# A change to a kernel

A Trainium2 kernel in Tile. Each change is traced through the code before it is run; then its result is given, and at the end why.

## The inputs

From the reference program:

~~~python
D_MODEL = 1024
BATCH = 1
SEQ = 256
DEPTH = 1
GRID_W = 64
CTX_LEN = 256
N_HEADS = 6
QK_NOPE_DIM = 128
QK_ROPE_DIM = 64
V_HEAD_DIM = 128
Q_LORA_RANK = 384
KV_LORA_RANK = 256
MLA_WIDTH = N_HEADS * V_HEAD_DIM
FOURIER_GROUPS = 4
FOURIER_GROUP_DIM = 64
FOURIER_WIDTH = FOURIER_GROUPS * FOURIER_GROUP_DIM
MIX_WIDTH = MLA_WIDTH + FOURIER_WIDTH
IN_PROJ_WIDTH = FOURIER_WIDTH + Q_LORA_RANK + KV_LORA_RANK + QK_ROPE_DIM
ROPE_BASE = 10000.0
Q_BLOCK = 128
N_EXPERTS = 32
TOP_K = 4
D_FF = 1024
SWIGLU_LIMIT = 7.0
SWIGLU_ALPHA = 1.702
EXPERT_BLOCK = 128
RMS_EPS = 1e-6
N_MOD = 6
D_A = D_MODEL // 2
GMLP_GROUPS = 4
GMLP_CHUNK = 128
D_B = D_MODEL // 2
CONV_WIDTH = 31
HEAD_DIM = 64
N_HEADS_2 = D_MODEL // 128
D_C = N_HEADS_2 * HEAD_DIM
MOBA_BLOCK = 256
MOBA_TOPK = 3
Q_CHUNK = 128
N_BRANCH = 3
D_BRANCH = 512
W_IN_COLS = 3 * D_A + 3 * D_B + 4 * D_C + N_BRANCH * D_MODEL
ALPHA = (2 * DEPTH) ** 0.25
BETA = (8 * DEPTH) ** -0.25
LN_EPS = 1e-5
DEPTH_3 = 2
N_MOD_3 = 9
def setup_inputs(seed=0):
    out = dict(first_inputs(seed))
    for name, value in second_inputs(seed + 1).items():
        if name != "x":
            out[name + "_2"] = value
    for name, value in third_inputs(seed + 2).items():
        if name != "x":
            out[name + "_3"] = value
    return out
def setup_inputs(seed=0):
    import zlib
    import numpy as np
    out = dict(_drawn_inputs(seed))
    spreads = {}
    factors = {'norm_ffn_post': 2.742,
     'norm_q_lat': 6.343,
     'b_gate': 8.0,
     'b_up': 8.0,
     'b_down': 8.0,
     'mod_b_3': 5.453,
     'norm_g_3': 3.539,
     'pool_scale_3': 6.277,
     'diff_lambda_3': 8.0,
     'diff_subln_g_3': 7.573}
    for name, (base, spread) in spreads.items():
        noise = np.random.default_rng([zlib.crc32(name.encode()), seed]).standard_normal(out[name].shape)
        drawn = base * np.exp(spread * noise) if base else spread * noise
        out[name] = jnp.asarray(drawn.astype(out[name].dtype))
    for name, factor in factors.items():
        out[name] = (out[name] * factor).astype(out[name].dtype)
    return out
~~~

## The kernel

This version passes the check below. Parts that the changes do not touch are left out, as marked.

~~~python
import math
from contextlib import ExitStack, contextmanager
import numpy as np
import concourse.bass as bass
import concourse.tile as tile
from concourse import mybir
F32 = mybir.dt.float32
F32R = mybir.dt.float32r
I32 = mybir.dt.int32
U32 = mybir.dt.uint32
AF = mybir.ActivationFunctionType
OP = mybir.AluOpType
# ... lines 13 to 15 left out
T = 256
D = 1024
KD = 8
NE = 32
# ... lines 20 to 119 left out
def emit(ctx, tc, A, out, dumps=None, upto=99):
    nc = tc.nc
    pe, act, dve, pool, sp = nc.tensor, nc.scalar, nc.vector, nc.gpsimd, nc.sync
    persist = ctx.enter_context(tc.tile_pool(name="persist", bufs=1))
    def pool_of(stack, name):
        return stack.enter_context(tc.tile_pool(name=name, bufs=1, reuse_waits="tile"))
    banks = {}
    def psum_use(stack, mm, ac, md):
        banks["pool"] = stack.enter_context(tc.tile_pool(name="psum", bufs=1, space=PSUM, reuse_waits="tile"))
# ... lines 129 to 131 left out
    def mm_tile(name="mm"):
        return bank("mm", name)
    def ac_tile(name="ac"):
        return bank("ac", name)
# ... lines 136 to 142 left out
    conA_pool_stack = ExitStack()
# ... lines 144 to 159 left out
    def router_constants():
        for n in ("sel", "strict", "iota32", "iota64"):
# ... lines 162 to 178 left out
    def token_sums(ps, k, last, ap, n):
        for i in range(n // 128):
            pe.matmul(ps[:, i:i + 1], ap[:, i * 128:(i + 1) * 128], ones[:, 0:1], start=k == 0 and i == 0,
                      stop=last, skip_group_check=True)
    def token_rows(ps, small, n):
        for i in range(n // 128):
            pe.transpose(ps[:, i * 128:(i + 1) * 128], small[:, i:i + 1].to_broadcast([128, 128]), ident)
        return ps[:, :n]
    def rms_rstd(tp, xs, dim, n, eps=eps6, sqtag=None, sqbufs=1, tile=None, keep=None):
        ps = (tile or mm_tile)("nps")
        for k, ap in enumerate(xs):
            if n == T:
                sq = persist.tile([128, n], F32, name="sq", bufs=2)
            else:
                sq = tp.tile([128, n], F32, name="sq", tag=sqtag, bufs=sqbufs)
            act.activation(sq, ap, AF.Square)
            token_sums(ps, k, k == len(xs) - 1, sq, n)
# ... lines 196 to 198 left out
        act.activation(sm[:, 0:n // 128], ps[:, :n // 128], AF.Sqrt, bias=eps, scale=1.0 / dim)
# ... lines 200 to 206 left out
    def transpose(dst, src):
        pe.transpose(dst, src, ident)
    ringA = persist_ring = ctx.enter_context(tc.tile_pool(name="ringA", bufs=1))
# ... lines 210 to 216 left out
        p, tag, bufs = ring["pat"][ring["n"] % len(ring["pat"])]
# ... lines 218 to 226 left out
    def krows(W, k0, nk):
        return W[k0 * 128:(k0 + nk) * 128, :].rearrange("(k p) n -> p k n", p=128)
    def split(dst_hi, dst_lo, src):
        act.activation(dst_hi, src, AF.Copy)
        dve.tensor_tensor(dst_lo, src, dst_hi.bitcast(F32), op=OP.subtract)
    def mm3(ps, w, xx, start, stop, **kw):
        (whi, wlo), (xhi, xlo) = w, xx
        pe.matmul(ps, whi, xhi, start=start, stop=False, **kw)
        pe.matmul(ps, whi, xlo, start=False, stop=False, **kw)
        return pe.matmul(ps, wlo, xhi, start=False, stop=stop, **kw)
    def v3(ps):
        return ps.rearrange("p (a t) -> p a t", t=T)
    class ModVec:
        def __init__(self, tp, W, c0, ng, cst, bias, dst, nvec, bank, dv=()):
# ... lines 241 to 252 left out
        def step(self):
# ... lines 254 to 258 left out
            elif self.acc is None:
# ... lines 260 to 271 left out
        def finish(self):
            rows = 32 * self.ng
            sb = persist.tile([128, 512], F32, name="modsb", tag="modsb")
            act.activation(sb[:rows], self.ps[:rows], AF.Copy)
            pt = self.bank("modpt")
            for b in range(4):
                pe.transpose(pt[:, b * rows:(b + 1) * rows], sb[:rows, b * 128:(b + 1) * 128], ident[:rows, :rows])
            v = pt[:, :4 * rows].rearrange("p (b j i) -> p j b i", b=4, i=32)
            for i in range(self.nvec):
                dve.tensor_tensor(self.dst(i).rearrange("p (j b) -> p j b", b=4), v[:, :, :, i],
                                  self.bias.rearrange("p (j b) -> p j b", b=4), op=OP.add)
    def phase1():
        with ExitStack() as st:
            p1 = pool_of(st, "p1")
            p1b = pool_of(st, "p1b")
            ssx = persist.tile([128, 2], F32, name="ssx")
            ring_use((p1b, "rawp", 1))
# ... lines 289 to 301 left out
            rs = [rms_rstd(p1, [src[:, k, :] for k in range(KD)], D, T, tile=ac_tile, keep=keep)
                  for src, keep in ((x, ssx), (xc, None))]
            rsb = p1.tile([128, 2, T], F32, name="rsb", tag="kvl")
            for i in range(2):
                act.activation(rsb[:, i], rs[i], AF.Copy)
# ... lines 307 to 319 left out
            def wsplit(src, w, name="w"):
                hl = [p1b.tile([128, 1536], F32R, name=n, tag=n, bufs=2) for n in ("whi", "wlo")]
                k, c = src.shape[1], src.shape[2]
# ... lines 323 to 326 left out
            kvps = [ac_tile("kv0"), ac_tile("kv1")]
            krps, ups = ac_tile("krp"), mm_tile("up")
            qps = [mm_tile("q0"), mm_tile("q1")]
            for c in range(4):
                for kk in range(2):
                    w = wsplit(win[c][:, kk:kk + 1, :], 1024)
                    for t in w:
                        act.activation(t[:, :, 960:], t[:, :, 896:960].bitcast(F32), AF.Copy)
                    k = 2 * c + kk
                    for s, src in ((1, xc), (0, x)):
# ... lines 337 to 339 left out
                        act.activation(hi, t, AF.Identity, bias=mod1[:, s, k:k + 1])
# ... lines 341 to 347 left out
                    mm3(krps, wc(896, 128), h2, f, l)
                    for i in range(2):
                        mm3(kvps[i], wc(640 + 128 * i, 128), h2, f, l)
                    for i in range(3):
                        mm3(qps[i // 2][:, (i % 2) * T:(i % 2) * T + T], wc(256 + 128 * i, 128), hx,
                            f and i % 2 == 0, l, skip_group_check=True)
                    for i in range(2):
                        ht = [t[:, 128 * i:128 * i + 128] for t in hx]
                        mm3(ups[:, i * T:(i + 1) * T], ht, wc(0, 256), f and i == 0, l, skip_group_check=True)
# ... lines 357 to 362 left out
            for i in range(2):
                act.activation(kvl[:, i, :], kvps[i], AF.Copy)
            for i in range(3):
                dve.tensor_copy(ql[:, i, :], qps[i // 2][:, (i % 2) * T:(i % 2) * T + T])
            dve.tensor_copy(kr, v3(krps))
            act.activation(u, v3(ups), AF.Copy)
            kvh = hl_tiles([2, 512])
            qlh = [p1.tile([128, 3, T], F32R, name=n, tag=n) for n in ("qlhi", "qllo")]
            r = rms_rstd(p1b, [kvl[:, i] for i in range(2)], 256, 512, sqtag="ysq", sqbufs=2)
# ... lines 372 to 378 left out
            def rotate(dst, src_sb):
                ps = mm_tile()
# ... lines 381 to 395 left out
            for h in range(6):
                ps = ac_tile("kn")
                for k in range(2):
                    mm3(ps, (wkv[k][0][:, 0, h * 256:h * 256 + 128], wkv[k][1][:, 0, h * 256:h * 256 + 128]),
                        (kvh[0][:, k], kvh[1][:, k]), k == 0, k == 1)
                act.activation(kn[:, h, :], ps, AF.Copy)
            for i in range(4):
                for g in range(2):
                    ps = ac_tile("v")
                    for k in range(2):
# ... lines 406 to 408 left out
                        mm3(ps[:, :384].rearrange("p (h c) -> p h c", h=3), xt, w, k == 0, k == 1)
                    if g:
                        act.activation(vv[:, i, g * 384:(g + 1) * 384], ps[:, :384], AF.Copy)
                    else:
                        dve.tensor_copy(vv[:, i, g * 384:(g + 1) * 384], ps[:, :384])
            for j in range(3):
                w = wsplit(wqr[j], 384)
                ps = mm_tile("qn")
                for i in range(2):
                    for k in range(3):
                        mm3(ps[:, i * T:(i + 1) * T], [t[:, k, 192 * i:192 * i + 128] for t in w],
                            [t[:, k, :] for t in qlh], k == 0, k == 2)
                act.activation(qn[:, 2 * j:2 * j + 2, :], v3(ps), AF.Copy, scale=sc)
                wr = [p1.tile([128, 3, 128], F32R, name=n, tag=n) for n in ("wrhi", "wrlo")]
                for t, d in zip(w, wr):
                    for i in range(2):
                        act.activation(d[:, :, 64 * i:64 * i + 64], t[:, :, 192 * i + 128:192 * i + 192].bitcast(F32),
                                       AF.Copy)
                ps = mm_tile("qr")
                for k in range(3):
                    mm3(ps[:, :T], [t[:, k, :] for t in wr], [t[:, k, :] for t in qlh], k == 0, k == 2)
                qr = p1.tile([128, T], F32, name="qr", bufs=2)
                act.activation(qr, ps[:, :T], AF.Copy, scale=sc)
# ... lines 432 to 439 left out
            mix = hl_tiles([KD, T])
            def four():
                ab = p1.tile([128, 2, 2, T], F32, name="ab", tag="kvl")
                for f in range(2):
                    ps = ac_tile("f1")
# ... lines 445 to 449 left out
                    act.activation(ab[:, f].rearrange("p v t -> p (v t)"), ps, AF.Copy)
                    ps = ac_tile("f2")
# ... lines 452 to 454 left out
                    act.activation(fr, ps[:, :T], AF.Copy)
                    ps = ac_tile("f3")
                    pe.matmul(ps[:, :T], wf[:, f, :], fr, start=True, stop=True)
                    split(mix[0][:, 6 + f, :], mix[1][:, 6 + f, :], ps[:, :T])
            def scores(h):
                b = 64 * (h % 2)
                out = []
                for i in range(2):
                    ps = mm_tile("S")
# ... lines 464 to 466 left out
                    out.append(ps)
                return out
            S = scores(0)
            for h in range(6):
                PT = p1.tile([128, 4, T], F32, name="PT", bufs=2)
                cur, S = S, scores(h + 1) if h < 5 else None
                for i in range(2):
# ... lines 474 to 477 left out
                    act.activation(P, ps, AF.Exp, bias=sm[:, 0:1], accum_out=sm[:, 2:3])
                    dve.reciprocal(sm[:, 3:4], sm[:, 2:3])
                    dve.tensor_scalar(P, P, sm[:, 3:4], None, op0=OP.mult)
                    pt = ac_tile("pt")
                    for k in range(4):
                        transpose(pt[:, k * 128:(k + 1) * 128], P[:, k * 128:(k + 1) * 128])
                    act.activation(PT[:, :, i * 128:(i + 1) * 128], pt.rearrange("p (k q) -> p k q", k=4), AF.Copy)
                ps = ac_tile("av")
                for k in range(4):
                    pe.matmul(ps[:, :T], vv[:, k, h * 128:(h + 1) * 128], PT[:, k, :], start=k == 0, stop=k == 3)
                split(mix[0][:, h, :], mix[1][:, h, :], ps[:, :T])
                if h == 0:
                    four()
            gp = vtile(8)
            dve.tensor_tensor(gp, mod1[:, 0, 16:24], V("norm_attn_post"), op=OP.mult)
            wst = persist.tile([128, KD, 3], F32, name="wst1")
            dve.memset(wst[:, :, 0], 1.0)
            dve.tensor_tensor(wst[:, :, 1], gp, gp, op=OP.mult)
            dve.tensor_copy(wst[:, :, 2], gp)
            router_constants()
            G = vtile(8)
            dve.scalar_tensor_tensor(G, mod1[:, 0, 32:40], 1.0, V("norm_ffn_pre"), op0=OP.add, op1=OP.mult)
            shift = mod1[:, 0, 24:32]
            wr = V("w_router").rearrange("p (k e) -> p k e", e=NE)
            gw, sw = [persist.tile([128, KD, NE], F32, name=n, tag="sq", bufs=2) for n in ("gw", "sw")]
            dve.tensor_tensor(sw, wr, shift[:, :, None].to_broadcast([128, KD, NE]), op=OP.mult)
            rr = persist.tile([128, 512], F32, name="rr", tag="modsb")
            rowc = rr[:, T:T + 2 * NE].rearrange("p (a e) -> p a e", a=2)
            dve.tensor_reduce(rowc[:, 0, :], sw.rearrange("p k e -> p e k"), axis=AX.X, op=OP.add)
            cps = ac_tile("rowc")
            pe.matmul(cps[:, :NE], ones, rowc[:, 0, :], start=True, stop=True)
            dve.tensor_tensor(rowc[:, 1, :], cps[:, :NE], con["b_r"], op=OP.add)
# ... lines 510 to 523 stand in the diff
                if k < KD:
                    c = 128 * (k % 2)
                    ws.append(wsplit(wor[k // 2][:, :, c:c + 128], 128))
# ... lines 527 to 556 stand in the diff
            act.activation(r, v[:, :, 0], AF.Sqrt, bias=eps6, scale=1.0 / D)
            dve.reciprocal(r, r)
            token_rows(rps[:, 0:T], r, T)
            act.activation(rr[:, :T], rps[:, :T], AF.Copy)
            dve.tensor_tensor(bb, v[:, :, 2], r, op=OP.mult)
            dve.scalar_tensor_tensor(bb, bb, 2.0, ssx, op0=OP.mult, op1=OP.add)
            dve.tensor_tensor(cc, v[:, :, 1], r, op=OP.mult)
            dve.tensor_tensor(cc, cc, r, op=OP.mult)
            dve.tensor_tensor(cc, cc, bb, op=OP.add)
            act.activation(r2, cc, AF.Sqrt, bias=eps6, scale=1.0 / D)
# ... lines 567 to 569 left out
            return wo, gp, rr, r2, gw, rowc[:, 1, :], G, shift
    wtiles = {}
    nload = [0]
    def load_upto(n):
        while nload[0] < min(n, 12 * NE):
            e, j = divmod(nload[0], 12)
            W = ("w_gate", "w_up", "w_down")[j // 4]
            wtiles.setdefault(e, [[], [], []])[j // 4].append(load(krows(A[W][e], 2 * (j % 4), 2), 2, 1024))
            nload[0] += 1
    def moe(wo, gp, rr, r2, gw, rowc, G, shift):
        with ExitStack() as st:
            ringB = pool_of(st, "ringB")
            b = [(ringB, "rawb", RB)] * RB
            ring["pat"] = ring["pat"][:NA] + b[NB:] + ring["pat"][NA:] + b[:NB]
            p = pool_of(st, "pm")
            braw = p.tile([128, 3, 512], F32, name="braw", tag="xg")
            sp.dma_start(braw, A["bexp"].rearrange("p (m n) -> p m n", n=512))
            load_upto(NSLOT)
# ... lines 588 to 611 stand in the diff
            dump("x1", x)
            def lows(n):
                for lo, pt, r, hi in pts[n:n + 2]:
# ... lines 615 to 623 stand in the diff
            lg = p.tile([128, 2, 32], F32, name="lgs")
            for i in range(2):
                dve.scalar_tensor_tensor(lg[:, i, :], lps[:, i * 32:(i + 1) * 32], r2[:, i:i + 1], rowc,
                                         op0=OP.mult, op1=OP.add)
            zero = p.tile([128, 512], F32R, name="zero", tag="g")
            pool.memset(zero.bitcast(F32), 0.0)
            m8 = p.tile([128, 2, 8], F32, name="m8")
            i8 = p.tile([128, 2, 8], U32, name="i8")
# ... lines 632 to 642 left out
            for i in range(2):
                dve.tensor_tensor(oh[:, i], con["iota32"][:, None, :].to_broadcast([128, 4, 32]),
                                  f8[:, i, 0:4, None].to_broadcast([128, 4, 32]), op=OP.is_equal)
                lsl = dve.tensor_reduce(sl[:, i, :], oh[:, i].rearrange("p j e -> p e j"), axis=AX.X, op=OP.add)
            rps = ac_tile("rk")
            pe.matmul(rps[:, 0:64], con["strict"], sl.rearrange("p i e -> p (i e)"), start=True, stop=False,
                      skip_group_check=True)
            pe.matmul(rps[:, 32:96].rearrange("p (i e) -> p i e", i=2), ones,
                      sl[:, 0:1, :].to_broadcast([128, 2, 32]), start=False, stop=False, skip_group_check=True)
            pe.matmul(rps[:, 64:96], ones, sl[:, 1, :], start=False, stop=True, skip_group_check=True)
            with tc.issue_after(lsl.ins):
# ... lines 654 to 659 left out
            def gates():
                dve.tensor_tensor(ex, m8[:, :, 0:4], m8[:, :, 0:1].to_broadcast([128, 2, 4]), op=OP.subtract)
# ... lines 662 to 664 left out
                dve.tensor_tensor(ex, ex, es[:, :, 1:2].to_broadcast([128, 2, 4]), op=OP.mult)
                for i in range(2):
                    dve.tensor_tensor(oh[:, i], oh[:, i], ex[:, i, :, None].to_broadcast([128, 4, 32]), op=OP.mult)
                    dve.tensor_reduce(wt[:, i, :], oh[:, i].rearrange("p j e -> p e j"), axis=AX.X, op=OP.add)
            acc = [ac_tile(f"acc{i}") for i in range(3)] + [md_tile("acc3")]
            for t in acc:
                pe.matmul(t, zero[:, 0:128], zero, start=True, stop=False, skip_group_check=True)
            def select(e, s0, sdst, pdst, q=""):
                for i in range(2):
                    if s0:
                        rs = p.tile([128, 1], F32, name="rs", tag="rs" + q, bufs=2)
                        dve.tensor_scalar(rs, rk[:, i, e:e + 1], float(-s0), None, op0=OP.add)
                    else:
                        rs = rk[:, i, e:e + 1]
                    if sdst is not None:
                        dve.tensor_scalar(sdst[:, i, :], con["iota64"][:, :64], rs, None, op0=OP.is_equal)
                    if pdst is not None:
# ... lines 682 to 705 stand in the diff
                    transpose(ps[:, i * 128:(i + 1) * 128], pw[:, i, :])
                act.activation(pet, ps[:, :T], AF.Copy)
            def bias_mm(ps, bs, m):
                pe.matmul(ps, bs, bhl[:, m, :], start=True, stop=False, skip_group_check=True)
            def ffn(e, xg, bs, ahead):
                ps = []
                for m in range(2):
                    t = mm_tile("gu")
                    bias_mm(t, bs, m)
                    for k in range(KD):
                        for hh in range(2):
                            pe.matmul(t[64 * hh:64 * hh + 64, :], xg[:, k, :],
# ... lines 718 to 721 left out
                    ps.append(t)
                return ps
            def swiglu(ps):
                g = p.tile([128, 512], F32, name="g")
                dve.tensor_scalar(g, ps[0], 7.0, None, op0=OP.min)
                s = p.tile([128, 512], F32, name="sg")
                act.activation(s, g, AF.Sigmoid, scale=1.702)
                dve.tensor_tensor(s, s, g, op=OP.mult)
                u = p.tile([128, 512], F32, name="uu")
# ... lines 731 to 733 left out
            def down(e, u, bs, ahead):
                pt = mm_tile("at")
                for b in range(4):
                    transpose(pt[:, b * 128:(b + 1) * 128], u[:, b * 128:(b + 1) * 128])
                at = p.tile([128, 4, 128], F32, name="at")
                act.activation(at, pt.rearrange("p (b s) -> p b s", b=4), AF.Copy)
                y = mm_tile("y")
# ... lines 741 to 749 left out
            def combine(ys, pet, r0, r1):
                for dt in range(KD):
                    pe.matmul(acc[dt // 2][:, (dt % 2) * T:(dt % 2) * T + T], ys[r0:r1, dt * 128:(dt + 1) * 128],
                              pet[r0:r1, :], start=False, stop=False, skip_group_check=True)
            def bias_sel(e, q=""):
                bs = p.tile([128, 128], F32R, name="bs", tag="bs" + q, bufs=1 if q else 2)
                dve.tensor_scalar(bs, con["sel"], float(e), None, op0=OP.is_equal)
                return bs
            def evac_y(y, ys, r0):
                act.activation(ys[r0:r0 + 64, 0:512], y[0:64, :], AF.Copy)
                dve.tensor_copy(ys[r0:r0 + 64, 512:], y[64:128, :])
            def overflow(e, cv, blk):
                with tc.If(cv > CAP * blk, preferred_fallthrough_block=False):
                    sel = p.tile([128, 2, 64], F32R, name="So", tag="S")
                    pw = p.tile([128, 2, 128], F32, name="Swo", tag="Sw")
                    dve.memset(pw, 0.0)
                    select(e, CAP * blk, sel, pw[:, :, :64], "o")
                    ov = p.tile([128, 2048], F32, name="ov", tag="yx")
                    xg = ov[:, D:D + 512].rearrange("p (k s) -> p k s", k=KD)
                    gather(sel, 64, xg)
                    pet = ov[:, D + 512:D + 512 + T]
                    weighted(pw, pet)
                    bs = bias_sel(e, "o")
                    y = down(e, swiglu(ffn(e, xg, bs, False)), bs, False)
                    ys = ov[:, 0:D]
                    evac_y(y, ys, 0)
# ... lines 776 to 787 stand in the diff
            def weighted_pair(e):
                pw = p.tile([128, 2, 128], F32, name="Sw", tag="Sw")
                for j in range(2):
                    select(e + j, 0, None, pw[:, :, 64 * j:64 * j + 64])
# ... lines 792 to 798 stand in the diff
                cv = nc.values_load(cnt[0:1, e:e + 1], min_val=0, max_val=T)
                overflow(e, cv, 1)
                bs = bias_sel(e)
# ... lines 802 to 807 stand in the diff
                if e % 2 == 0:
                    ys = p.tile([128, D], F32, name="ys")
                    pet = weighted_pair(e)
                if e % 4 == 3 and e + 1 < NE:
                    xg = gather_batch(e // 4 + 1)
                y = down(e, u, bs, True)
                evac_y(y, ys, 64 * (e % 2))
                if e % 2:
                    pend = (ys, pet, 0, 128)
            combine(*pend)
            yx = p.tile([128, KD, T], F32, name="yx", tag="yx")
            gp = vtile(8)
            dve.tensor_tensor(gp, mod1[:, 0, 40:48], V("norm_ffn_post"), op=OP.mult)
# ... lines 821 to 824 left out
            act.activation(rs, r, AF.Copy)
            xhl = hl_tiles([KD, T])
            for k in range(KD):
                dve.scalar_tensor_tensor(yx[:, k, :], ya[k], gp[:, k:k + 1], rs, op0=OP.mult, op1=OP.mult)
# ... lines 829 to 841 left out
    class Weights:
# ... lines 843 to 848 left out
        def get(self, i):
            if i in self.ready:
                return self.ready.pop(i)
# ... lines 852 to 855 left out
            for a, b in ((0, h), (h, k)):
                whi, wlo = [self.p.tile([128, 1024], F32R, name=n, tag=n, bufs=m)[:, :h * c].rearrange(
                    "p (k n) -> p k n", n=c) for n, m in (("whi", NHI), ("wlo", NLO))]
                act.activation(whi, t[:, a:b, :], AF.Copy)
                dve.tensor_tensor(wlo, t[:, a:b, :], whi.bitcast(F32), op=OP.subtract)
                hi.append(whi)
                lo.append(wlo)
# ... lines 863 to 893 left out
    def fm_tiles(W, cis, hl, nk, evacs):
        if not isinstance(cis, (list, tuple)):
            cis, evacs = [cis], [evacs]
        ws = [W.get(ci) for ci in cis]
        pss = [mm_tile() for _ in cis]
        if len(cis) == 1:
            for j in range(2):
                for k in range(nk):
                    mm3(pss[0][:, j * T:(j + 1) * T], wcols(ws[0], k, j), pair(hl, k), k == 0, k == nk - 1)
        else:
            for k in range(nk):
                for w, ps in zip(ws, pss):
                    for j in range(2):
                        mm3(ps[:, j * T:(j + 1) * T], wcols(w, k, j), pair(hl, k), k == 0 and j == 0, k == nk - 1,
                            skip_group_check=True)
        for ps, evac in zip(pss, evacs):
# ... lines 910 to 914 left out
    def tm_mm(w, hl, nk, evac):
        ps = mm_tile()
# ... lines 917 to 924 left out
    def v3(ps):
        return ps.rearrange("p (a t) -> p a t", t=T)
    def ln_stats(tp, tiles, dim, eps, n=T):
        ps = mm_tile("lnm")
# ... lines 929 to 931 left out
        act.activation(sm[:, 0:n // 128], ps[:, :n // 128], AF.Copy, scale=1.0 / dim)
# ... lines 933 to 935 left out
        return rms_rstd(tp, tiles, dim, n, eps=eps)
    def phase2(xhl):
        with ExitStack() as st:
            p = pool_of(st, "p2")
            w2, wb, wo2 = A["w_in_2"], A["w_branch_2"], A["w_out_2"]
            order = {}
            specs = []
            def add(key, ap, k, c):
                order[key] = len(specs)
                specs.append((ap, k, c))
# ... lines 946 to 957 left out
            W = Weights(pw, specs)
# ... lines 959 to 975 left out
            def cp(dst, i, **kw):
                return lambda ps: act.activation(dst[:, 2 * i:2 * i + 2, :], v3(ps), AF.Copy, **kw)
            def cpt(dst, i):
                return lambda ps: act.activation(dst[:, :, 256 * i:256 * i + 256], v3(ps), AF.Copy)
            def fn(dst, i, f):
                return lambda ps: act.activation(dst[:, 2 * i:2 * i + 2, :], v3(ps), f)
# ... lines 982 to 988 left out
            fm_tiles(W, [order["c_q", i] for i in range(2)], xhl, 8, [cp(cq, i, scale=0.125) for i in range(2)])
            for i in range(2):
                fm_tiles(W, order["c_k", i], xhl, 8, cp(ck, i))
            for i in range(2):
                tm_tiles(W, order["c_v", i], xhl, 8, cpt(cv, i))
            att = t4("att")
            dist = cb["dist"].rearrange("p (i k) -> p i k", i=2)
            def attention():
                for j in range(4):
                    aps = ac_tile("attn")
                    PTs = []
                    for hh in range(2):
# ... lines 1001 to 1004 left out
                        pt = ac_tile("pt")
                        ps = ac_tile("S")
                        sm = p.tile([128, 2, 4], F32, name="sm2", bufs=2)
                        for i in range(2):
# ... lines 1009 to 1015 left out
                            act.activation(P[:, :nk], P[:, :nk], AF.Exp, bias=sm[:, i, 0:1], accum_out=sm[:, i, 1:2])
                            dve.reciprocal(sm[:, i, 2:3], sm[:, i, 1:2])
                            dve.tensor_scalar(P[:, :nk], P[:, :nk], sm[:, i, 2:3], None, op0=OP.mult)
                            for k in range(i + 1):
                                transpose(pt[:, k * T + i * 128:k * T + i * 128 + 128], P[:, k * 128:(k + 1) * 128])
                        act.activation(PT[:, 0, :], pt[:, 0:T], AF.Copy)
                        act.activation(PT[:, 1, 128:], pt[:, T + 128:], AF.Copy)
                        PTs.append(PT)
# ... lines 1024 to 1031 left out
                    act.activation(att[:, j, :], aps[:, :T], AF.Copy)
            attn = attention()
            side.append(attn)
# ... lines 1035 to 1037 left out
            for i in range(2):
                fm_tiles(W, order["b_val", i], xhl, 8, cp(bval, i))
            for i in range(2):
                def ev(ps, i=i):
                    g = p.tile([128, 2, T], F32, name="gtmp", bufs=1)
                    act.activation(g, v3(ps), AF.Sigmoid)
                    dve.tensor_tensor(glu[:, 2 * i:2 * i + 2, 30:], g, bval[:, 2 * i:2 * i + 2, :], op=OP.mult)
                fm_tiles(W, order["b_glu", i], xhl, 8, ev)
# ... lines 1046 to 1057 left out
            for i in range(2):
                tm_tiles(W, order["a_v", i], xhl, 8, cpt(av, i))
            cvn = conv()
            side.append(cvn)
            mod0 = mod3_steps(p, [(0, 0)], ())
            side.append(mod0)
            au, bg, cg = t4("au"), t4("bg"), t4("cg")
            for i in range(2):
                fm_tiles(W, order["a_u", i], xhl, 8, cp(au, i))
            for i in range(2):
                def ev(ps, i=i):
                    g = p.tile([128, 2, T], F32, name="gtmp", bufs=1)
                    act.activation(g, v3(ps), AF.Silu)
                    pool.tensor_tensor(au[:, 2 * i:2 * i + 2, :], g, au[:, 2 * i:2 * i + 2, :], op=OP.mult)
                fm_tiles(W, order["a_g", i], xhl, 8, ev)
# ... lines 1073 to 1077 left out
            act.activation(mv[:, :, 2:3], mv[:, :, 1:2], AF.Sqrt, bias=eps5)
# ... lines 1079 to 1084 left out
            for n, dst in (("b_g", bg), ("c_g", cg)):
                for i in range(2):
                    fm_tiles(W, order[n, i], xhl, 8, fn(dst, i, AF.Silu))
            ya = ys_tiles(0)
            for g in range(4):
                ps = ac_tile("z")
# ... lines 1091 to 1094 left out
                dve.tensor_tensor(z, ps[:, :T].rearrange("p (i t) -> p i t", i=2),
                                  rows["sg_b_2"][:, None, g * 128:(g + 1) * 128].to_broadcast([128, 2, 128]), op=OP.add)
# ... lines 1097 to 1100 left out
            def merge_branch(n):
                for c in range(2):
                    gm = p.tile([128, 4, T], F32, name="gm", tag="gm")
                    for i in range(2):
                        fm_tiles(W, order["m", n, 2 * c + i], xhl, 8, fn(gm, i, AF.Sigmoid))
                    yield
                    w = W.get(order["br", n, c])
                    for jj in range(2):
                        ps = mm_tile()
                        for j2 in range(2):
                            for k in range(4):
                                mm3(ps[:, j2 * T:(j2 + 1) * T], wcols(w, k, 2 * jj + j2), pair(yhl[n], k), k == 0, k == 3)
                        o = slice(4 * c + 2 * jj, 4 * c + 2 * jj + 2)
                        gj = gm[:, 2 * jj:2 * jj + 2, :]
                        if n == 0:
                            dve.tensor_tensor(mixed[:, o, :], v3(ps), gj, op=OP.mult)
                        else:
                            dve.tensor_tensor(gj, v3(ps), gj, op=OP.mult)
# ... lines 1119 to 1133 left out
            for k in range(4):
                dve.scalar_tensor_tensor(cacc[:, k, :], cacc[:, k, :], V("cv_ln_g_2", k, 1), r,
                                         op0=OP.mult, op1=OP.mult)
                act.activation(cacc[:, k, :], cacc[:, k, :], AF.Silu, bias=V("cv_ln_b_2", k, 1))
# ... lines 1138 to 1148 left out
            wst = p.tile([128, KD, 4], F32, name="wst")
            dve.memset(wst[:, :, 0], 1.0)
            dve.tensor_tensor(wst[:, :, 1], g, g, op=OP.mult)
            dve.tensor_tensor(wst[:, :, 2], g, b, op=OP.mult)
            dve.tensor_tensor(wst[:, :, 3], b, b, op=OP.mult)
            cps = md_tile("lnc")
            for k in range(KD):
                pe.matmul(cps[:, 0:4], ones, wst[:, k, :], start=k == 0, stop=k == KD - 1)
# ... lines 1157 to 1159 left out
            G = vtile(8)
            dve.scalar_tensor_tensor(G, mod3[:, 0, 8:16], 1.0, V("norm_g_3", 0, 8), op0=OP.add, op1=OP.mult)
            sh = mod3[:, 0, 0:8]
            hps, sps = ac_tile("lns0"), ac_tile("lns")
            v = sps[:, 0:16].rearrange("p (i c) -> p i c", i=2)
            first = [True]
            def shifted(i, srow):
                c = slice(2 * i, 2 * i + 2)
                dve.tensor_tensor(x[:, c, :], x[:, c, :], srow[:, None, :].to_broadcast([128, 2, T]), op=OP.subtract)
                sq = p.tile([128, 2, T], F32, name="lnsq", tag="gtmp", bufs=1)
                act.activation(sq, x[:, c, :], AF.Square)
                for k in range(2):
                    for j in range(2):
                        t = slice(128 * j, 128 * j + 128)
                        for src, o, n in ((x[:, 2 * i + k, t], 0, 3), (sq[:, k, t], 4, 2)):
                            pe.matmul(v[:, j, o:o + n], src, wst[:, 2 * i + k, 0:n], start=first[0],
# ... lines 1176 to 1178 left out
            for i in range(4):
                w = W.get(order["o", i])
                ps = mm_tile()
                for j in range(2):
                    for k in range(KD):
                        mm3(ps[:, j * T:(j + 1) * T], wcols(w, k, j), pair(mhl, k), k == 0, k == KD - 1)
# ... lines 1185 to 1229 left out
    def phase3(hhl):
        with ExitStack() as st:
# ... lines 1232 to 1255 left out
            W = Weights(pw, specs)
# ... lines 1257 to 1259 left out
            last = {}
# ... lines 1261 to 1266 left out
            class Norm:
# ... lines 1268 to 1271 left out
                def add(self, j, ps):
# ... lines 1273 to 1276 left out
                    self.sq[j] = p.tile([128, 2 * T], F32, name="sq2", bufs=4)
# ... lines 1278 to 1287 left out
            def modulate(i, s, norm):
                G = vtile(8)
# ... lines 1290 to 1368 left out
                        ps = ac_tile("pm")
# ... lines 1370 to 1377 left out
            def diff_mix(norm):
# ... lines 1379 to 1394 left out
                sg = p.tile([128, 1], F32, name="sgl")
# ... lines 1396 to 1400 left out
                def head(h):
# ... lines 1402 to 1415 left out
                    pt = ac_tile("pt")
# ... lines 1417 to 1561 left out
~~~

## The check

Each version is built for the chip and then run in the instruction-level simulator with its race detector on. The run must end, and the outputs must be finite and agree with the reference within bounds. A version can fail by a data race, a semaphore race, a deadlock, NaN or inf, wrong values, a read of memory that it has not written, or a refusal by the build. The simulator fills memory that was never written with NaN and refuses most reads of bytes that still belong to an earlier tile. Tile gives a tile its slot at its first write; tiles of one tag take their slots in the order in which the code first writes them, while other ready work may be reordered; a deadlock over slots is found when the kernel is built.

## Change 1, to the kernel above

~~~diff
--- before.py
+++ after.py
@@ -510,14 +510,22 @@
             dve.tensor_tensor(gw, wr, G[:, :, None].to_broadcast([128, KD, NE]), op=OP.mult)
             sps = ac_tile("wos")
             v = sps[:, 0:8].rearrange("p (i c) -> p i c", i=2)
-            wo, sqs, xys = [], [], []
-            def stats(j):
-                for k in (2 * j, 2 * j + 1):
+            wo, parts = [], []
+            def part(k0, n, ps):
+                sq = p1b.tile([128, 512], F32, name="ysq", bufs=2)[:, :n * T]
+                xy = p1b.tile([128, 2, T], F32, name="xy", bufs=2)[:, :n]
+                act.activation(sq, ps, AF.Square)
+                dve.tensor_tensor(xy, x[:, k0:k0 + n, :], v3(ps), op=OP.mult)
+                parts.append((k0, n, sq, xy))
+            def stats():
+                k0, n, sq, xy = parts.pop(0)
+                for j in range(n):
+                    k = k0 + j
                     for i in range(2):
                         c = slice(i * 128, i * 128 + 128)
-                        pe.matmul(v[:, i, 0:2], sqs[j][:, T * (k % 2):T * (k % 2) + T][:, c], wst[:, k, 0:2],
+                        pe.matmul(v[:, i, 0:2], sq[:, j * T:(j + 1) * T][:, c], wst[:, k, 0:2],
                                   start=k == 0 and i == 0, stop=k == KD - 1, skip_group_check=True)
-                        pe.matmul(v[:, i, 2:3], xys[j][:, k % 2, c], wst[:, k, 2:3], start=False, stop=k == KD - 1,
+                        pe.matmul(v[:, i, 2:3], xy[:, j, c], wst[:, k, 2:3], start=False, stop=k == KD - 1,
                                   skip_group_check=True)
             ws = []
             def wo_split(k):
@@ -527,30 +535,29 @@
             wo_split(0)
             wo_split(1)
             preload(AF.Sqrt)
-            for j in range(4):
-                ps = mm_tile("wo")
-                for jj in range(2):
-                    k0 = 2 * j + jj
-                    o = ps[:, jj * T:(jj + 1) * T]
-                    w = ws.pop(0)
-                    with ExitStack() as order:
-                        if k0:
-                            order.enter_context(tc.issue_after(last.ins))
-                        for k in range(KD):
-                            last = mm3(o, [t[:, k, :] for t in w], [t[:, k, :] for t in mix], k == 0, k == KD - 1)
-                    if not jj:
-                        wo_split(k0 + 2)
-                        if j:
-                            stats(j - 1)
-                sq = p1b.tile([128, 512], F32, name="ysq", bufs=2)
-                xy = p1b.tile([128, 2, T], F32, name="xy", bufs=2)
-                act.activation(sq, ps, AF.Square)
-                dve.tensor_tensor(xy, x[:, 2 * j:2 * j + 2, :], v3(ps), op=OP.mult)
-                wo_split(2 * j + 3)
-                sqs.append(sq)
-                xys.append(xy)
-                wo.append(ps)
-            stats(3)
+            for k0 in range(KD):
+                if k0 == KD - 1:
+                    o = ac_tile("wo7")[:, :T]
+                elif k0 % 2:
+                    o = ps[:, T:]
+                else:
+                    ps = mm_tile("wo")
+                    o = ps[:, :T]
+                w = ws.pop(0)
+                with ExitStack() as order:
+                    if k0:
+                        order.enter_context(tc.issue_after(last.ins))
+                    for k in range(KD):
+                        last = mm3(o, [t[:, k, :] for t in w], [t[:, k, :] for t in mix], k == 0, k == KD - 1)
+                if parts:
+                    stats()
+                if k0 >= KD - 2:
+                    part(k0, 1, o)
+                elif k0 % 2:
+                    part(k0 - 1, 2, ps)
+                wo_split(k0 + 2)
+                wo.append(o)
+            stats()
             t = persist.tile([128, 2, 6], F32, name="wot")
             r, r2, bb, cc = (t[:, :, i] for i in range(4))
             rps = ac_tile("wor")
@@ -588,24 +595,27 @@
             hhi, hlo = hl_tiles([2, D])
             bhl = p.tile([128, 3, 512], F32R, name="bhl")
             bhi = p.tile([128, 3, 512], F32R, name="bhi", tag="yx")
+            act.activation(bhi, braw, AF.Copy)
+            act.activation(bhl[0:64], braw[0:64], AF.Copy)
             lps = ac_tile("lg")
             pts = []
             for k in range(KD):
-                y = p.tile([128, T], F32, name="y1", tag=("sg", "uu")[k % 2])
-                ly = dve.scalar_tensor_tensor(y, wo[k // 2][:, (k % 2) * T:(k % 2) * T + T], gp[:, k:k + 1], rr[:, :T],
+                y = p.tile([128, T], F32, name="y1", **(dict(tag=("sg", "uu")[k % 2]) if k % 4 < 2 else dict(tag="pet", bufs=2)))
+                ly = dve.scalar_tensor_tensor(y, wo[k], gp[:, k:k + 1], rr[:, :T],
                                               op0=OP.mult, op1=OP.mult)
                 if k in (3, 6, 7):
                     ly = dve.tensor_tensor(x[:, k, :], x[:, k, :], y, op=OP.add)
                 else:
                     lx = pool.tensor_tensor(x[:, k, :], x[:, k, :], y, op=OP.add)
                 for i in range(2):
-                    pe.matmul(lps[:, i * 32:(i + 1) * 32], x[:, k, i * 128:(i + 1) * 128], gw[:, k, :],
+                    lm = pe.matmul(lps[:, i * 32:(i + 1) * 32], x[:, k, i * 128:(i + 1) * 128], gw[:, k, :],
                               start=k == 0 and i == 0, stop=k == KD - 1, skip_group_check=True)
                 if k % 4 == 3:
                     for i in range(2):
                         pt = mm_tile("ht")
-                        for j in range(4):
-                            transpose(pt[:, j * 128:(j + 1) * 128], x[:, k - 3 + j, i * 128:(i + 1) * 128])
+                        with tc.issue_after(lm.ins):
+                            for j in range(4):
+                                transpose(pt[:, j * 128:(j + 1) * 128], x[:, k - 3 + j, i * 128:(i + 1) * 128])
                         c = slice(128 * (k - 3), 128 * (k + 1))
                         lh = act.activation(hhi[:, i, c], pt, AF.Copy, scale=r2[:, i:i + 1])
                         pts.append((hlo[:, i, c], pt, r2[:, i:i + 1], hhi[:, i, c].bitcast(F32)))
@@ -615,9 +625,6 @@
                     dve.scalar_tensor_tensor(lo, pt, r, hi, op0=OP.mult, op1=OP.subtract)
             with tc.issue_after(ly.ins):
                 lows(0)
-            with tc.issue_after(lh.ins):
-                act.activation(bhi, braw, AF.Copy)
-                act.activation(bhl[0:64], braw[0:64], AF.Copy)
             with tc.issue_after(lx.ins):
                 pool.tensor_tensor(bhl[64:128], braw[64:128], bhi[64:128].bitcast(F32), op=OP.subtract)
             preload(AF.Exp)
@@ -682,24 +689,33 @@
                         n = pdst.shape[2]
                         dve.tensor_scalar(pdst[:, i, :], con["iota64"][:, :n], rs, wt[:, i, e:e + 1],
                                           op0=OP.is_equal, op1=OP.mult)
+            def gather_mm(o, d, sel):
+                j = 0
+                for i in range(2):
+                    for part in (hhi, hlo):
+                        pe.matmul(o, part[:, i, d * 128:(d + 1) * 128], sel[:, i, :], start=j == 0, stop=j == 3)
+                        j += 1
+            def gather_out(xg, v, d0, m, on_act):
+                if m > 2:
+                    n = v.shape[2]
+                    for f, op in ((G, OP.mult), (shift, OP.add)):
+                        dve.tensor_tensor(xg, v, f[:, d0:d0 + m, None].to_broadcast([128, m, n]), op=op)
+                        v = xg
+                    return
+                for d in range(m):
+                    g, c = [f[:, d0 + d:d0 + d + 1] for f in (G, shift)]
+                    if on_act:
+                        act.activation(xg[:, d, :], v[:, d, :], AF.Identity, bias=c, scale=g)
+                    else:
+                        dve.tensor_scalar(xg[:, d, :], v[:, d, :], g, c, op0=OP.mult, op1=OP.add)
             def gather(sel, n, xg):
                 m = 512 // n
                 for d0 in range(0, KD, m):
                     ps = mm_tile("xg")
-                    for d in range(m):
-                        j = 0
-                        for i in range(2):
-                            for part in (hhi, hlo):
-                                pe.matmul(ps[:, d * n:(d + 1) * n], part[:, i, (d0 + d) * 128:(d0 + d + 1) * 128],
-                                          sel[:, i, :], start=j == 0, stop=j == 3)
-                                j += 1
                     v = ps.rearrange("p (d s) -> p d s", s=n)
                     for d in range(m):
-                        o, k = xg[:, d0 + d, :], d0 + d
-                        if d0 // m % 2:
-                            act.activation(o, v[:, d, :], AF.Identity, bias=shift[:, k:k + 1], scale=G[:, k:k + 1])
-                        else:
-                            dve.tensor_scalar(o, v[:, d, :], G[:, k:k + 1], shift[:, k:k + 1], op0=OP.mult, op1=OP.add)
+                        gather_mm(v[:, d, :], d0 + d, sel)
+                    gather_out(xg[:, d0:d0 + m, :], v, d0, m, d0 // m % 2)
             def weighted(pw, pet):
                 ps = mm_tile("pwt")
                 for i in range(2):
@@ -776,12 +792,27 @@
                     combine(ys, pet, 0, 64)
                     if blk < 3:
                         overflow(e, cv, blk + 1)
-            def gather_batch(b):
+            def gather_first():
                 sel = p.tile([128, 2, 256], F32R, name="S", tag="S")
+                choose(sel, 0)
+                xg = p.tile([128, KD, 256], F32, name="xg", tag="xg")
+                gather(sel[:, :, :64], 64, xg[:, :, :64])
+                return sel, xg
+            def gather_rest(sel, xg):
+                for d0 in range(0, KD, 2):
+                    ps = mm_tile("xg")
+                    v = ps[:, :384].rearrange("p (d s) -> p d s", s=192)
+                    for d in range(2):
+                        gather_mm(v[:, d, :], d0 + d, sel[:, :, 64:])
+                    gather_out(xg[:, d0:d0 + 2, 64:], v, d0, 2, d0 // 2 % 2)
+            def choose(sel, b):
                 for i in range(2):
                     dve.tensor_tensor(sel[:, i].rearrange("p (j s) -> p j s", j=4),
                                       con["iota64"][:, None, :64].to_broadcast([128, 4, 64]),
                                       rk[:, i, 4 * b:4 * b + 4, None].to_broadcast([128, 4, 64]), op=OP.is_equal)
+            def gather_batch(b):
+                sel = p.tile([128, 2, 256], F32R, name="S", tag="S")
+                choose(sel, b)
                 xg = p.tile([128, KD, 256], F32, name="xg", tag="xg")
                 gather(sel, 256, xg)
                 return xg
@@ -792,7 +823,7 @@
                 pet = p.tile([128, T], F32, name="pet", tag="pet", bufs=2)
                 weighted(pw, pet)
                 return pet
-            xg = gather_batch(0)
+            sel, xg = gather_first()
             gates()
             pend = None
             for e in range(NE):
@@ -802,6 +833,8 @@
                 j = 64 * (e % 4)
                 ps = ffn(e, xg[:, :, j:j + 64], bs, True)
                 u = swiglu(ps)
+                if not e:
+                    gather_rest(sel, xg)
                 if pend:
                     combine(*pend)
                     pend = None
~~~

### Trace

1. Hunks in order.
 - `stats`/`part`: per-pair statistics become a queue `parts`; tiles `ysq` and `xy`, sliced to n columns.
 - wo loop: eight trips; four `mm_tile("wo")` plus one `ac_tile("wo7")`; `wo` becomes eight slices.
 - moe head: the `bhi`/`bhl[0:64]` copies move up; `y1` for k%4>=2 uses tag "pet"; `ht` transposes are issued after `lm`.
 - `gather`: split into `gather_mm` and `gather_out`, with a broadcast DVE path for m>2.
 - `gather_first`, `gather_rest`, `choose`: batch 0 is gathered in two parts, with `sel` (tag "S") and `xg` (tag "xg") kept between them.
 - `xg = gather_batch(0)` becomes `sel, xg = gather_first()`.
 - Loop body: `if not e: gather_rest(sel, xg)` after `swiglu`.

2. Statistics queue by hand.
 - k0=0: `parts` is empty and nothing is appended.
 - k0=1: part(0,2).
 - k0=2: stats covers k=0,1, with `start` true at k=0, i=0.
 - k0=3: part(2,2). k0=4: stats for 2,3. k0=5: part(4,2).
 - k0=6: stats for 4,5, then part(6,1). k0=7: stats for 6, then part(7,1). The final `stats()` covers 7.
 - Each k is counted once. With two slots, the fifth part (k=7) takes the slot of part 4, whose statistics were issued at k0=6. No slot cycle exists here.

3. Shapes in `part`. For n=1, `v3(ps)` on [128,256] gives [128,1,256], matching `xy[:, :1]` and `x[:, k0:k0+1, :]`. `sq[:, :256]` matches `o`. For n=2 the widths are 512. Legal.

4. PSUM of wo. `mm` tiles start at k0=0,2,4,6, four as before, and k0=7 goes to an `ac` bank. Could a third ac tile block? Three `acc` tiles come from `ac_tile` and stay live together, so that tag has at least three slots. `wos`, `wo7` and `wor` fit. `lg` needs only one of these slots released, and the reads of `wos` all precede it. `wo7` is last read by `y1` at k=7, before `rk` in code. Each odd group's `start` in a shared bank clears bits only after the even group has finished, and its data stay. This agrees with the Trainium skill's PSUM page: `first_mm` clears bits, not data.

5. Weight splits. Calls now run 0, 1, then 2 to 9, guarded by `if k < KD`. That is the same sequence as before. Split k0+2 reuses the slot of k0 after its matmuls are in the code. Balanced.

6. moe head. `y1` takes sg, uu, pet, pet, sg, uu, pet, pet. `pet` is [128,T] F32 with `bufs=2`, as in `weighted_pair`. `bhi` and `bhl[0:64]` read `braw`, which `sp.dma_start(braw, ...)` fills earlier in code. The pool op still reads `bhi[64:128]` after its ACT write. Transposes after `lm` depend on x sums and on banks of wo slices 0 to 3, then 4 to 6, all already read by that k. No edge leads back to them.

7. `gather_out` for m=8: output [128,8,64], PSUM input v, and `f[:, 0:8, None]` broadcast to [128,8,64]. One PSUM tensor input, F32 to SBUF: legal. The second pass reads `xg` in place at equal addresses. The value is G*v+shift, as before. m=2 keeps the per-column path and alternates engines.

8. `gather_rest` shapes: `ps[:, :384]` viewed as [128,2,192]. `sel[:, :, 64:]` is 192 wide, and each output lies in one 2 KiB bank. Columns 64 to 255 of `xg` are written before expert 1 reads `xg[:, :, 64:128]`. Values and first reads are sound.

9. Lifetime of `sel`. In `gather_first`, `sel = p.tile([128, 2, 256], F32R, name="S", tag="S")`. The pool is `p = pool_of(st, "pm")`, whose `bufs=1`, and the call gives no `bufs`, so tag "S" has one slot. Its last accessor is now `gather_mm(..., sel[:, :, 64:])` in `gather_rest`. Does another tile of tag "S" come between?

10. Loop trip e=0 in code order:
 - `cv = nc.values_load(...)`
 - `overflow(e, cv, 1)`
 - `bs = bias_sel(e)`
 - `ps = ffn(...)`, `u = swiglu(ps)`
 - `gather_rest(sel, xg)`

 Inside `overflow` is `sel = p.tile([128, 2, 64], F32R, name="So", tag="S")`, first written by `select(e, CAP * blk, sel, ...)`. That write stands before `gather_rest`. The name `sel` there is local, so the outer handle still means batch 0. `So` needs the only "S" slot, which is released only after every accessor of batch 0's `sel`, including the sixteen-per-bank-pair matmuls of `gather_rest`.

11. Correction of the count: `gather_rest` issues 4 matmuls for each of 8 d, 32 in all. All 32 read `sel`.

12. Could the scheduler run `gather_rest` before the `If` and close the matter? Its outputs are `mm_tile("xg")`. The overflow body also takes mm tiles: `gather` one, `weighted` one, `ffn` two, and `down` "at" and "y", all earlier in code. Tiles of one tag are first written in code order, so `gather_rest` cannot take its mm bank until the overflow tiles have been written. The `If` is also scheduled as one unit, so its mm tiles cannot be split from its `So` write. The cycle is: `So` waits for `sel` release; release waits for `gather_rest`; `gather_rest` waits for mm tiles behind the `If`. Whether the branch is taken at run time does not matter, because slots are given at build.

13. The old form had no such cycle. `gather_batch(0)` finished reading "S" before the loop, and `gather_batch(e // 4 + 1)` at e%4==3 both allocates and reads between two overflows. Tag "xg" has no such conflict, since overflow keeps its xg in `ov`, tag "yx".

14. Weighing: the statistics, PSUM and broadcast changes close. The one fault is the single "S" slot held across `overflow(0, ...)`. It depends on no timing and is met on every schedule while slots are assigned, before any value is computed. A stale read of `sel` would require the slot to be given away early, which the release rule forbids. The forecast is a deadlock over slots, found at build.

Verdict before the run: it deadlocks (chance of passing: 6 in 100).

### Result

The version deadlocked.

~~~text
DeadlockException: Deadlock detected!
Tile bs_3320 (needed by I-3321, InstTensorScalarPtr from kernel.py::772) is waiting for a slot of tag 'bs' (without tag= or offset=, a tile's tag is its name) of pool 'pm' (bufs=2); all of that tag's slots are held by bs_2245, bs_2810.
Tile So_1847 (needed by I-1846, BassTileConditionalBlock from kernel.py::778) is waiting for a slot of tag 'S' of pool 'pm' (bufs=1); all of that tag's slots are held by S_1784.
Tile raw_2253 (needed by I-2254, InstDMACopy from kernel.py::223) is waiting for a slot of tag 'raw' (without tag= or offset=, a tile's tag is its name) of pool 'ringA' (bufs=5); all of that tag's slots are held by raw_1625, raw_1627, raw_1629, raw_1655, raw_1657.
Tile rawb_2271 (needed by I-2272, InstDMACopy from kernel.py::223) is waiting for a slot of tag 'rawb' (without tag= or offset=, a tile's tag is its name) of pool 'ringB' (bufs=11); all of that tag's slots are held by rawb_1641, rawb_1643, rawb_1645, rawb_1647, rawb_1649, rawb_1651, rawb_1653, rawb_1659, rawb_1661, rawb_1663, rawb_1665.
If the tiles on a line above must be live at the same time, raise bufs= for their tag or give some of them another tag.
  line 1590, in kernel: with tile.TileContext(nc) as tc, ExitStack() as ctx:
~~~

## Trying a fix

Steps 9 to 12 found it: S_1784 is batch 0's `sel`, holding the one slot of 'S' in 'pm', and So_1847 is the overflow tile that the conditional block I-1846 needs before `gather_rest` can run. The waits for bs_3320, raw_2253 and rawb_2271 stand behind that block.

~~~diff
--- before.py
+++ after.py
@@ -794,5 +794,5 @@
                         overflow(e, cv, blk + 1)
             def gather_first():
-                sel = p.tile([128, 2, 256], F32R, name="S", tag="S")
+                sel = p.tile([128, 2, 256], F32R, name="S", tag="ys")
                 choose(sel, 0)
                 xg = p.tile([128, KD, 256], F32, name="xg", tag="xg")
~~~

`overflow` keeps its own `ys` in `ov`, so tag "ys" is first needed by `evac_y` of expert 0, after `gather_rest` in code; batch 0's `sel` can hold it across the block. Its 2 KiB per partition fit in the 4 KiB of `ys`, so space does not grow. Tag "S" is free for `So`. What remains is a second fault hidden by the build stop, in the broadcast path or the split gather, both of which trace cleanly. Chance of passing: 85 in 100.

The patched version passed the check.

The run confirms that moving batch 0's `sel` to tag "ys" cures the fault for the check; the patched version was not run on a chip. All of change 1's other lines stay, though no run tested each hunk alone. The price is a new dependence: expert 0's `evac_y` must wait until `gather_rest` has read `sel`. That "ys" is first needed there rests on printed lines; left-out ones were not seen.

## Why change 1 failed

The deciding rule is that a tag's slot is handed on after every accessor of its tile, while tiles of one tag are first written in code order. It comes from Tile's slot and release rules. Before the change, `gather_batch(0)` finished reading `sel` before the loop, so no overflow stood between the tile's first write and its last read.

On a chip. The build stops while the instructions are being ordered, so no program exists and nothing reaches a chip.

The trace in hindsight. The forecast was right, and by the real cause. Steps 9, 10 and 12 decided it and hold. Step 2's "part 4" holds only if it means part(4,2), the third part, whose statistics are issued at k0=6; the fourth part, part(6,1), has its statistics at k0=7 and sits in the other slot. The count in step 11 holds: 8 values of d times 4 matmuls is 32. Step 12's mm edge is inferred from the order rule, since the message prints no mm tile. Step 4 leans on the slot count of "ac" in left-out lines, inferred from the three live `acc` tiles. The patched version keeps every other part of the change, so the statistics queue, `wo7`, the broadcast path and the moved copies pass the check together.

To carry over. When a change keeps a tile live across later code, such as splitting a gather in two, list every tile of the same tag first written between its first and last access, including those inside a conditional block, and check that the tag's `bufs` cover all that must be live at once. The build deadlocks where they do not and the last access cannot run before the tile that waits for the slot.
